# A change to a kernel

A Trainium2 kernel in raw Bass. Each change is traced through the code before it is run; then its result is given, and at the end why.

## The inputs

From the reference program:

~~~python
D_MODEL = 1024
BATCH = 1
SEQ = 256
DEPTH = 2
NSA_HEADS = 8
NSA_HEAD_DIM = 64
NSA_KV_HEADS = 2
NSA_GROUP = NSA_HEADS // NSA_KV_HEADS
NSA_WIDTH = NSA_HEADS * NSA_HEAD_DIM
KV_WIDTH = NSA_KV_HEADS * NSA_HEAD_DIM
CMP_LEN = 32
CMP_STRIDE = 16
CMP_HIDDEN = 256
SLC_LEN = 64
SLC_TOPN = 16
WINDOW = 512
Q_BLOCK = 128
RET_HEADS = 4
RET_HEAD_DIM = 128
RET_WIDTH = RET_HEADS * RET_HEAD_DIM
RET_CHUNK = 128
MEM_LEN = 256
MEM_HEADS = 4
MEM_HEAD_DIM = D_MODEL // MEM_HEADS
D_FF = 2816
EPS = 1e-6
NEG = -1e30
IN_SIZES = (NSA_WIDTH,
            KV_WIDTH, KV_WIDTH,
            KV_WIDTH, KV_WIDTH,
            KV_WIDTH, KV_WIDTH,
            NSA_HEADS * 3,
            RET_WIDTH, RET_WIDTH, RET_WIDTH, RET_WIDTH)
IN_WIDTH = sum(IN_SIZES)
IN_OFFSETS = tuple(int(o) for o in np.cumsum(IN_SIZES)[:-1])
CHUNK = 64
POOL_WIDTH = D_MODEL // 2
POOL_WINDOWS = (2, 4, 8, 16)
N_POOL_GROUPS = len(POOL_WINDOWS)
POOL_GROUP = POOL_WIDTH // N_POOL_GROUPS
HEAD_DIM = 64
def setup_inputs(seed=0):
    out = dict(first_inputs(seed))
    for name, value in second_inputs(seed + 1).items():
        if name != "x":
            out[name + "_2"] = value
    return out
def setup_inputs(seed=0):
    import zlib
    import numpy as np
    out = dict(_drawn_inputs(seed))
    spreads = {}
    factors = {'ffn1_post_g': 2.892,
     'ret_gn_g': 3.911,
     'xa_pre_g': 2.73,
     'ffn2_pre_g': 3.61,
     'ffn2_post_g': 4.885,
     'g_pre_mix_2': 3.092,
     'pool_scale_2': 5.69,
     'g_post_mix_2': 4.824,
     'g_pre_ffn_2': 4.545,
     'g_post_ffn_2': 5.03}
    for name, (base, spread) in spreads.items():
        noise = np.random.default_rng([zlib.crc32(name.encode()), seed]).standard_normal(out[name].shape)
        drawn = base * np.exp(spread * noise) if base else spread * noise
        out[name] = __import__('jax').numpy.asarray(drawn.astype(out[name].dtype))
    for name, factor in factors.items():
        out[name] = (out[name] * factor).astype(out[name].dtype)
    return out
~~~

## The kernel

This version passes the check below. Parts that the changes do not touch are left out, as marked.

~~~python
from contextlib import ExitStack
import numpy as np
import concourse.bass as bass
from concourse import mybir
F32 = mybir.dt.float32
F32R = mybir.dt.float32r
I32 = mybir.dt.int32
ALU = mybir.AluOpType
ACT = mybir.ActivationFunctionType
AX = mybir.AxisListType
T = 256
DM = 1024
# ... lines 13 to 24 left out
NSPLIT = 3
AHEAD = 2
NG = 2
NREG = 13312
# ... lines 29 to 34 stand in the diff
        self.n, self.value, self.counted = 0, {}, False
# ... lines 36 to 42 left out
    def at(self, *name):
        return self.sem, self.value[name] if self.counted else self.step
    def last(self):
# ... lines 46 to 49 left out
    def wait_ge(self, sem, value):
        if self.met.get(sem.name, 0) < value:
            self.met[sem.name] = value
            self.e.wait_ge(sem, value)
# ... lines 54 to 59 left out
def constants():
# ... lines 61 to 67 left out
    end = start + 31
# ... lines 69 to 108 left out
def weight_items(A):
# ... lines 110 to 113 left out
    for s, (kind, l, f) in enumerate(STAGES):
# ... lines 115 to 152 left out
        elif kind == "sparse":
            wi = A["w_in_2"][l, :, :]
            for k0, k1 in ((0, 3), (3, 6), (6, 8)):
                item(s, "index", rows(wi, k0, k1, 2048, 2632), k1 - k0, 584)
# ... lines 157 to 163 stand in the diff
            for j in range(18):
                if j < 16:
                    item(s, "ff1", rows(f1, 0, 8, 256 * j, 256 * j + 256), 8, 256)
                if j >= 2:
                    item(s, "ff2", rows(f2, 2 * j - 4, 2 * j - 2, 0, 1024), 2, 1024)
    return out
def gain_rows(A):
    out = []
    for s, (kind, l, f) in enumerate(STAGES):
# ... lines 173 to 177 left out
        name = {"ffn": f + "_pre_g", "hybrid": "mix_pre_g", "memory": "xa_pre_g", "sparse": "g_pre_mix_2",
                "relu": "g_pre_ffn_2"}[kind]
# ... lines 180 to 182 left out
            out.append(((s, "ret"), [(0, A["ret_gn_g"][l, :]), (512, A["nsa_out_g"][l, :])]))
    out.append(((12, "post"), [(0, A["g_post_ffn_2"][1, :])]))
    return out
def home_of(items):
    place, before = [], []
    taken = [None] * (NSPLIT + 1)
    own, outs = False, 0
    for i, ((s, tag, c), src, k, n) in enumerate(items):
        if tag == "q_r" and not own:
            own, outs = True, 0
        if own and tag == "w_out":
            outs += 1
            own = outs < 3
        p = min(range(NSPLIT if own else NSPLIT + 1), key=lambda j: -1 if taken[j] is None else taken[j])
        place.append(p)
        before.append(taken[p])
        taken[p] = i
    return place, before
def build(nc, A, out):
    ctx = ExitStack()
    with ctx:
# ... lines 204 to 207 left out
        RAW = sb("raw", NRAW * 2048)
# ... lines 209 to 221 left out
        R = sb("region", NREG)
# ... lines 223 to 226 left out
        PS = ctx.enter_context(nc.psum_tensor("ps", [128, 8, 512], F32))
# ... lines 228 to 255 left out
        R2 = {"ffn": R2F, "relu": R2F, "hybrid": R2H, "memory": R2M}
# ... lines 257 to 284 left out
        HN = R[:, 3072:4096].rearrange("p (m n) -> p m n", m=2)
        UP, UPB = PS[:, 0:2, 0:256], PS[:, 0:2, 256:512]
        GATE, GATEB = PS[:, 2:4, 0:256], PS[:, 2:4, 256:512]
# ... lines 288 to 294 stand in the diff
        kvT = R[:, 1024:2048]
# ... lines 296 to 337 left out
        U = R[:, 4352:5376]
# ... lines 339 to 347 left out
        sPT = [R[:, 5376:6400], R[:, 2048:3072]]
# ... lines 349 to 356 stand in the diff
        items = weight_items(A)
        number = {x[0]: i for i, x in enumerate(items)}
        place, before = home_of(items)
        homes = [(WHI[:, i * 2048:(i + 1) * 2048], WLO[:, i * 2048:(i + 1) * 2048]) for i in range(NSPLIT)]
# ... lines 361 to 383 left out
        def kind_of(s):
            return STAGES[s][0]
        FIRST = {"ffn": (("gate", 0), ("up", 0)), "relu": (("ff1", 0), ("ff1", 1)), "hybrid": (("v_r", 0), ("v_r", 1)),
                 "memory": (("wq", 0), ("wq", 1)), "sparse": (("index", 0), ("index", 1), ("index", 2))}
        BY_K = {"ffn": False, "relu": False, "hybrid": True, "memory": False, "sparse": True}
        def first_items(s):
            return [number[s, tag, c] for tag, c in FIRST[kind_of(s)]]
        def sync(e):
            q = Queue(e)
            def load(i):
                (s, tag, c), src, k, n = items[i]
                dst = raw_of(i).rearrange("p (k n) -> p k n", k=k)
                if i >= NRAW:
                    q.wait_ge(*dve.at("lo", i - NRAW))
                if tag != "q_n":
                    e.dma_start(dst, src).then_inc(*raw_in[i % NRAW].did(("raw", i)))
                    return
                for f in range(2):
                    for a in range(2):
                        c0 = 256 * a + 128 * c + 64 * f
                        o = dst[:, :, f * 128 + a * 64:f * 128 + a * 64 + 64]
                        e.dma_start(o, rows(src, 0, 8, c0, c0 + 64)).then_inc(*raw_in[i % NRAW].did(("raw", i)))
# ... lines 406 to 420 left out
        def gpsimd(e):
            q = Queue(e)
            def tt(o, a, b, op, *names):
                q.wait_ge(*pool.last())
                e.tensor_tensor(o, a, b, op).then_inc(*pool.did(*names))
# ... lines 426 to 460 left out
            def small_loads():
# ... lines 462 to 468 left out
                q.wait_ge(*pool.last())
                e.memset(SC[:, :], 0.0).then_inc(*pool.did(("sc",)))
                q.wait_ge(*pool.last())
                e.memset(PC[:, :], 0.0).then_inc(*pool.did(("pc",)))
            def ffn(s):
                relu = kind_of(s) == "relu"
                for j in range(2 if relu else 1, 15 if relu else 10):
                    if s == 0 and j == 1:
                        small_loads()
                    if s in (0, 4) and j == 5:
                        q.wait_ge(*dve.at("hidden", s, 0))
# ... lines 480 to 483 left out
                    q.wait_ge(*act.at("hidden_hi", s, j))
                    tt(HL[j % 2], H[:, j % 2, :], HH[j % 2].bitcast(F32), ALU.subtract, ("hidden", s, j))
            def hybrid(s):
                l = STAGES[s][1]
                q.wait_ge(*dve.at("hidden", s - 1, 10))
# ... lines 489 to 491 left out
                q.wait_ge(*pool.last())
# ... lines 493 to 522 left out
            def sparse(s):
                l = STAGES[s][1]
                q.wait_ge(*dve.at("hidden", s - 1, 15 if l else 10))
# ... lines 526 to 543 left out
                q.wait_ge(*pool.last())
# ... lines 545 to 549 left out
            q.wait_ge(*pool.last())
            e.memset(MHALF, -0.5).then_inc(*pool.did(("mhalf",)))
            q.wait_ge(*pool.last())
# ... lines 553 to 560 left out
        def scalar(e):
            q = Queue(e)
            at = {"split": 0}
            def put(o, i, f, *names, **kw):
                q.wait_ge(*act.last())
                e.activation(o, i, f, **kw).then_inc(*act.did(*names))
            def split_to(i):
                while at["split"] <= min(i, len(items) - 1):
                    n = at["split"]
                    at["split"] += 1
                    k, w = items[n][2:4]
                    raw, hi = raw_of(n), homes[place[n]][0]
                    q.wait_ge(*raw_in[n % NRAW].at("raw", n))
                    if before[n] is not None:
                        q.wait_ge(*pe.at("used", before[n]))
                    if place[n] == NSPLIT and memory_last(n) is not None:
                        q.wait_ge(*pe.at("used", memory_last(n)))
                    for h in range(2):
                        c = slice(h * k * w // 2, (h + 1) * k * w // 2)
                        put(hi[:, c], raw[:, c], ACT.Copy, ("hi", n, h))
            def take(s, tag, c, ahead=AHEAD):
                split_to(number[s, tag, c] + ahead)
            def square(o, i, ss, scale, *names):
                put(o, i, ACT.Square, *names, scale=scale, accum_out=ss)
# ... lines 585 to 590 stand in the diff
                    q.wait_ge(*pe.at("y", s - 1, m, n))
                    square(SQ[:, n * 512:n * 512 + 512], PS[:, 4 + 2 * m + n, :], pssq[:, 2 * m + n:2 * m + n + 1], scale, ("post_sq", s, m, n))
            def row_square(s, m):
                for h in range(2):
# ... lines 595 to 597 left out
                        q.wait_ge(*x_in[m].at("x", m))
# ... lines 599 to 614 stand in the diff
                    split_to(i1 + 1)
                halves(s, 1, 0, 2)
# ... lines 617 to 625 stand in the diff
                    q.wait_ge(*pe.at("first", s, m))
                    if relu:
                        q.wait_ge(*pool.at("r2", s, m))
                        put(G[:, m, :], PS[:, m, :], ACT.Relu, ("first_g", s, m), scale=r2[:, m:m + 1])
# ... lines 630 to 644 stand in the diff
                        z, zb = ff1_banks(j)
                        if j < 15:
                            put(Gv[j % 2], zb, ACT.Copy, ("zb", s, j))
                        take(s, "ff2", j - 2)
                    else:
# ... lines 650 to 659 left out
                        if j == 10:
                            split_to(number[s, "up", 10] + 3)
                        if j < 10:
                            take(s, "down", j - 1)
# ... lines 664 to 669 stand in the diff
                    put(HH[j % 2], H[:, j % 2, :], ACT.Copy, ("hidden_hi", s, j))
# ... lines 671 to 709 left out
            def hybrid(s):
                l = STAGES[s][1]
                for m in range(2):
                    q.wait_ge(*pe.at("first", s, m))
# ... lines 714 to 803 left out
            def memory(s):
# ... lines 805 to 808 left out
                def scores(c):
                    o = 2 * (c % 2)
                    q.wait_ge(*dve.at("ms_max", l, c))
                    for m in range(2):
                        put(mP[:, c, m, :], PS[:, c % 2, m * 256:(m + 1) * 256], ACT.Exp, ("ms_exp", l, c, m), scale=0.0625,
                            bias=nb[:, o + m:o + m + 1], accum_out=den[:, o + m:o + m + 1])
# ... lines 815 to 820 left out
                for m in range(2):
                    q.wait_ge(*pe.at("first", s, m))
# ... lines 823 to 843 left out
            def sparse(s):
                l = STAGES[s][1]
                def natural(banks, o, name):
                    q.wait_ge(*pe.at(name, l))
                    for m in range(2):
                        put(o[:, m * 512:(m + 1) * 512], PS[:, banks[m], :], ACT.Copy, (name, l) if m else (name, l, 0),
                            scale=r2[:, m:m + 1])
# ... lines 851 to 862 left out
                for m in range(2):
                    q.wait_ge(*pe.at("first", s, m))
# ... lines 865 to 879 left out
                q.wait_ge(*dve.at("score", l, 0))
# ... lines 881 to 884 left out
                natural((0, 1), V, "v")
                exps("s", l, 0, 128, sP, 1.0)
                exps("s", l, 1, 128, sP, 1.0)
# ... lines 888 to 895 stand in the diff
                exps("s", l, 2, 256, sP, 1.0)
                for a in range(2):
                    q.wait_ge(*pe.at("pooled", l, a))
# ... lines 899 to 913 stand in the diff
                {"ffn": ffn, "relu": ffn, "hybrid": hybrid, "memory": memory, "sparse": sparse}[kind_of(s)](s)
            for m in range(2):
                post_square(12, m)
        def vector(e):
            q = Queue(e)
            at = {"split": 0}
            def tt(o, a, b, op, *names):
                q.wait_ge(*dve.last())
                e.tensor_tensor(o, a, b, op).then_inc(*dve.did(*names))
            def ts(o, a, s1, s2, op0, op1=ALU.bypass, *names):
                q.wait_ge(*dve.last())
                e.tensor_scalar(o, a, s1, s2, op0, op1).then_inc(*dve.did(*names))
            def stt(o, a, s, b, op0, op1, *names):
                q.wait_ge(*dve.last())
                e.scalar_tensor_tensor(o, a, s, b, op0, op1).then_inc(*dve.did(*names))
            def cp(o, a, *names):
                q.wait_ge(*dve.last())
                e.tensor_copy(o, a).then_inc(*dve.did(*names))
            def red(o, a, op, *names):
                q.wait_ge(*dve.last())
                e.tensor_reduce(o, a, AX.X, op).then_inc(*dve.did(*names))
# ... lines 935 to 950 stand in the diff
# ... lines 951 to 953 left out
            def halves(s, m, half, bank):
                hi, lo = columns(ahv, m, half), columns(alv, m, half)
                q.wait_ge(*act.at("a_hi", s, m, half))
                tt(lo, PS[:, bank, :].rearrange("p (k n) -> p k n", k=4), hi.bitcast(F32), ALU.subtract, ("a", s, m, half))
# ... lines 958 to 971 left out
            def renew(s, m):
                q.wait_ge(*pool.at("post_root", s, m))
                for h in range(2):
                    c = tokens(m, h)
# ... lines 976 to 981 stand in the diff
# ... lines 982 to 984 left out
            def post(s, m):
                if s == 0:
                    q.wait_ge(*x_in[m].at("x", m))
# ... lines 988 to 1003 stand in the diff
                halves(s, 0, 1, 1)
                post(s, 1)
                mean_square(s, 0)
                split_to(i0 + 1)
# ... lines 1008 to 1018 left out
            def small_setup():
# ... lines 1020 to 1027 left out
                for n, shift in enumerate((0.0, 0.25 * TWO_PI)):
# ... lines 1029 to 1033 left out
                    ts(nrd, nrd, ROUND, None, ALU.subtract)
                    for c in (PI_A, PI_B, PI_C):
                        stt(ang, nrd, -c, ang, ALU.mult, ALU.add)
                    ts(ang, ang, shift, None, ALU.add)
# ... lines 1038 to 1043 stand in the diff
                    if relu:
                        tt(HN[:, m, :], G[:, m, :], G[:, m, :], ALU.mult, ("hn", s, m))
                    else:
                        stt(G[:, 2 + m, 0:256], G[:, m, 0:256], 1.0, PS[:, m, 0:256], ALU.add, ALU.mult)
# ... lines 1048 to 1064 stand in the diff
                            tt(Gv[j % 2], Gv[j % 2], z, ALU.add, ("ff1", s, j))
                            stt(Gv[j % 2], Gv[j % 2], 0.0, R2V, ALU.max, ALU.mult)
                        else:
                            q.wait_ge(*pe.at("ff1", s, j))
# ... lines 1069 to 1072 left out
                    else:
# ... lines 1074 to 1076 left out
                        take(s, "up", j)
                        q.wait_ge(*act.at("gb", s, j))
                        tt(Gv[j % 2], Gv[j % 2], GATE, ALU.add, ("gate", s, j))
                        tt(Gv[j % 2], Gv[j % 2], R2V, ALU.mult, ("gate_scaled", s, j))
# ... lines 1081 to 1087 stand in the diff
                        else:
                            take(s, "down", j - 1)
                            q.wait_ge(*act.at("ub", s, j))
                            tt(Gv[j % 2], Gv[j % 2], UP, ALU.add, ("up", s, j))
# ... lines 1092 to 1094 left out
                            positions()
# ... lines 1096 to 1101 stand in the diff
                take(s, "ff2" if relu else "down", 15 if relu else 10)
# ... lines 1103 to 1115 left out
            def hybrid(s):
                l = STAGES[s][1]
                take(s, "cmp", 0)
                q.wait_ge(*act.at("r2b", s))
# ... lines 1120 to 1210 left out
                for m in range(2):
                    for half in range(2):
                        hi, lo = columns(mhv, m, half), columns(mlv, m, half)
# ... lines 1214 to 1288 left out
            def memory(s):
                l = STAGES[s][1]
                def scores(c):
                    o = 2 * (c % 2)
                    q.wait_ge(*pe.at("ms", l, c))
                    red(mx[:, o:o + 2], PS[:, c % 2, :].rearrange("p (m n) -> p m n", m=2), ALU.max)
                    ts(nb[:, o:o + 2], mx[:, o:o + 2], -0.0625, None, ALU.mult, ALU.bypass, ("ms_max", l, c))
                    q.wait_ge(*act.at("ms_exp", l, c, 1))
                    rcp(den[:, o:o + 2], den[:, o:o + 2])
                    for m in range(2):
                        ts(mP[:, c, m, :], mP[:, c, m, :], den[:, o + m:o + m + 1], None, ALU.mult, ALU.bypass, ("ms", l, c, m))
                def outs(c):
                    q.wait_ge(*act.at("mo_hi", l, c))
                    hi, lo = ahv[:, 2 * c:2 * c + 2, :], alv[:, 2 * c:2 * c + 2, :]
# ... lines 1303 to 1307 left out
                q.wait_ge(*act.at("r2b", s))
# ... lines 1309 to 1324 left out
            def sparse(s):
# ... lines 1326 to 1332 left out
                def score(m):
# ... lines 1334 to 1339 left out
                def select(m):
                    w = 128 * (m + 1)
                    sc = SCO[:, m * 128:m * 128 + w]
                    for _ in range(8):
                        q.wait_ge(*dve.last())
                        e.max(top8, sc).then_inc(*dve.did())
                        q.wait_ge(*dve.last())
# ... lines 1347 to 1382 left out
                head(2)
# ... lines 1384 to 1406 stand in the diff
                {"ffn": ffn, "relu": ffn, "hybrid": hybrid, "memory": memory, "sparse": sparse}[kind_of(s)](s)
            for m in range(2):
                post(12, m)
        def tensor(e):
# ... lines 1411 to 1423 left out
            def weights(i):
                q.wait_ge(*dve.at("lo", i))
                return halves_of(i)
            def blocks(s, m, half, bank):
                for k in range(4):
                    c = m * DM + (half * 4 + k) * 128
                    turned(PS[:, bank, k * 128:(k + 1) * 128], XN[:, c:c + 128], 128, *([("a_turned", s, m, half)] if k == 3 else []))
            def turn_tokens(s, m, half):
                if s < 12:
                    q.wait_ge(*dve.at("xn", s, m, half))
                    blocks(s, m, half, 2 * m + half)
            def turn(s):
                it, by_k = first_items(s), BY_K[kind_of(s)]
                def scales():
                    for m in range(2):
                        q.wait_ge(*pool.at("r2", s, m))
                        turned(PS[:, 7, m * 128:(m + 1) * 128], r2[:, m:m + 1].broadcast_to([128, 128]), 128, *([("r2_turned", s)] if m else []))
                parts = [(i, n, kk) for i, n in enumerate(it) for kk in range(items[n][2])]
                def product(m, ahead):
                    for x, (i, n, kk) in enumerate(parts):
# ... lines 1444 to 1450 left out
                        hi, lo = weights(n)
# ... lines 1452 to 1454 left out
                        for o, c in outs:
                            names = []
                            if kk == nk - 1 and c.stop == w:
                                names = [("used", n)] if m else []
                                names += [("first", s, m)] if n == it[-1] else []
                            three(o, ahv[:, k, ms], alv[:, k, ms], hi[:, kk, c], lo[:, kk, c], k == 0, k == 7, *names)
                if s == 0:
# ... lines 1462 to 1469 stand in the diff
                    c = slice(f * 128, (f + 1) * 128)
                    three(o, hi[:, k, c], lo[:, k, c], xh[:, k, :], xl[:, k, :], k == 0, k == 7, *(names if k == 7 else ()))
            def up(s, tag, c, bank, *names, n=2):
                i = number[s, tag, c]
                hi, lo = weights(i)
                for f in range(n):
                    up_tile(hi, lo, f, bank, f, ahv, alv, *((("used", i), *names) if f == n - 1 else ()))
            def wide(i, f, bank, *names):
                hi, lo = weights(i)
                c = slice(f * 128, (f + 1) * 128)
                for k in range(8):
                    mm(PS[:, bank, :], hi[:, k, c], axv[:, k, :], k == 0, False)
                for k in range(8):
                    mm(PS[:, bank, 0:256], lo[:, k, c], ahv[:, k, :], False, k == 7, *(names if k == 7 else ()))
            def wide_pair(i, first, second, *names):
                wide(i, *first)
                wide(i, *second, ("used", i), *names)
            def narrow_pair(i, first, second, *names):
                hi, lo = weights(i)
                up_tile(hi, lo, *first, 0, ahv, alv)
                up_tile(hi, lo, *second, 0, ahv, alv, ("used", i), *names)
            def down_half(w, ah, al, m, kk, n, start, stop, *names):
                hi, lo = w
# ... lines 1493 to 1500 left out
            def last_downs(s, its, acts, waits, hook=None):
                for x, (i, m, kk, n) in enumerate(LAST):
# ... lines 1503 to 1508 left out
                    end = i == 1 and kk == 1
# ... lines 1510 to 1512 left out
            def eight(s, tag, order, waits, betweens=(), hook=None):
# ... lines 1514 to 1520 left out
                last_downs(s, its, acts, lambda i, m: waits(order[2 + i], m), hook)
            def turned_pair(src, bank, f0, *names):
                for f in range(2):
                    for m in range(2):
                        turned(PS[:, bank, f * 256 + m * 128:f * 256 + (m + 1) * 128], src[:, m, (f0 + f) * 128:(f0 + f + 1) * 128], 128,
                               *(names if (f, m) == (1, 1) else ()))
# ... lines 1527 to 1533 left out
                turned(PS[:, 2, 128:130], pos_row, 2, ("pos",))
# ... lines 1535 to 1557 stand in the diff
                        if j >= 2:
# ... lines 1559 to 1562 left out
                        if j == 1:
                            q.wait_ge(*dve.at("hn", s, 1))
# ... lines 1565 to 1567 left out
                            q.wait_ge(*dve.at("hidden", s, 0))
                            wide(i, 0, 0, ("used", i), ("up", s, 1))
                        else:
                            q.wait_ge(*dve.at("up", s, j - 1))
# ... lines 1572 to 1576 left out
                    if relu or j < 10:
                        q.wait_ge(*hidden(n))
# ... lines 1579 to 1582 left out
            def natural_part(s, tag, c, banks, w, *names):
                i = number[s, tag, c]
                hi, lo = weights(i)
                for kk in range(4):
                    k = 4 * c + kk
                    for m in range(2):
                        ms = slice(m * 128, (m + 1) * 128)
                        end = (("used", i), *names) if (kk, m) == (3, 1) else ()
                        three(PS[:, banks[m], 0:w], ahv[:, k, ms], alv[:, k, ms], hi[:, kk, :], lo[:, kk, :], k == 0, k == 7, *end)
            def natural(s, tag, banks, w, *names):
                for c in range(2):
                    natural_part(s, tag, c, banks, w, *(names if c else ()))
            def memory_piece(s, p):
                l = STAGES[s][1]
                if p < 8:
                    c, f = p // 2, p % 2
                    i = number[s, "wk", c]
                    hi, lo = weights(i)
# ... lines 1601 to 1606 left out
                hi, lo = weights(i)
# ... lines 1608 to 1610 left out
                for kk in range(4):
                    k = 4 * c + kk
                    end = (("memory", l, p), *([("used", i)] if m else [])) if kk == 3 else ()
                    three(PS[:, 3, :], mhv[:, k, ms], mlv[:, k, ms], hi[:, kk, :], lo[:, kk, :], k == 0, k == 7, *end)
            def hybrid(s):
# ... lines 1616 to 1731 left out
                def scores(u):
                    m, g, br = HUNITS[u]
                    w, b = 128 * (m + 1), 4 + 2 * (u % 2)
                    if u >= 2:
                        q.wait_ge(*dve.at("h_shift", l, u - 2, 3))
                    elif u == 1:
                        q.wait_ge(*dve.at("ret_centred", l))
                    for i in range(4):
                        mm(PS[:, b + i // 2, (i % 2) * 256:(i % 2) * 256 + w], qT[g * 64:g * 64 + 64, i, m * 128:(m + 1) * 128],
                           kvv[g * 64:g * 64 + 64, 2 * br, 0:w], True, True, *([("h_scores", l, u)] if i == 3 else []))
# ... lines 1742 to 1784 left out
            def memory(s):
                l = STAGES[s][1]
                def scores(c):
                    q.wait_ge(*(dve if c >= 2 else act).at("mq", l, c))
                    if c >= 2:
                        q.wait_ge(*act.at("ms_exp", l, c - 2, 1))
                    for m in range(2):
                        for k in range(2):
                            mm(PS[:, c % 2, m * 256:(m + 1) * 256], mqv[:, 2 * c + k, m * 128:(m + 1) * 128], mkv[:, 2 * c + k, :], k == 0, k == 1,
                               *([("ms", l, c)] if (m, k) == (1, 1) else []))
# ... lines 1795 to 1821 left out
                hi, lo = weights(i)
                up_tile(hi, lo, 0, 3, 0, ahv, alv)
                scores(0)
                up_tile(hi, lo, 1, 3, 1, ahv, alv, ("used", i), ("mq", l, 3))
# ... lines 1826 to 1839 left out
            def sparse(s):
# ... lines 1841 to 1854 left out
                def scores(u):
                    m, g = SUNITS[u]
                    w, b = 128 * (m + 1), SBANK[u]
                    for i in range(4):
                        r, c = slice((i % 2) * 64, (i % 2) * 64 + 64), (i // 2) * 256
                        mm(PS[:, b + i % 2, c:c + w], sqT[r, 2 * g + i // 2, m * 128:(m + 1) * 128], skT[r, 2 * g + i // 2, 0:w], True, True,
                           *([("s_scores", l, u)] if i == 3 else []))
# ... lines 1862 to 1868 left out
                def values(u):
# ... lines 1870 to 1874 left out
                    for i in range(4):
                        h = 4 * g + 2 * (i % 2) + i // 2
# ... lines 1877 to 1890 stand in the diff
                q.wait_ge(*pool.at("ik_rope", l))
# ... lines 1892 to 1906 left out
                natural_part(s, "v", 1, (0, 1), 512, ("v", l))
                q.wait_ge(*act.at("index", l, 1))
                q.wait_ge(*act.at("skT", l, 1))
# ... lines 1910 to 1925 stand in the diff
                        o = PS[:, MEANBANK[a], (g % 2) * 256:(g % 2) * 256 + 256]
# ... lines 1927 to 1958 stand in the diff
                {"ffn": ffn, "relu": ffn, "hybrid": hybrid, "memory": memory, "sparse": sparse}[kind_of(s)](s)
# ... lines 1960 to 1989 left out
~~~

## The check

Each version is built for the chip and then run in the instruction-level simulator with its race detector on. The run must end, and the outputs must be finite and agree with the reference within bounds. A version can fail by a data race, a semaphore race, a deadlock, NaN or inf, wrong values, a read of memory that it has not written, or a refusal by the build. The simulator fills memory that was never written with NaN and refuses most reads of bytes that still belong to an earlier tile. The race detector takes semaphore waits and drains, with what follows from them, as order. Queue order serves between TensorE's matmuls and transposes, except in the row-tile case below; on another engine it does not order a compute instruction's write after an earlier compute instruction's read, whatever the distance. It also counts as data races, when nothing orders them, two engines on one PSUM bank and 32-partition quadrant, reads included; two matmuls from different row tiles of one tiling mode into one bank and quadrant; and two Pool instructions in which different Q7 cores both read or both write the same 16 partitions, the cores being counted from each operand's start partition. A wait on an engine's compute instruction covers its earlier compute instructions. Most reads of SBUF or PSUM bytes last written under another tensor's name are refused, padding included.

## Change 1, to the kernel above

~~~diff
--- before.py
+++ after.py
@@ -29,6 +29,7 @@
 LAST = tuple((0, m, kk, n) for m in range(2) for kk in range(2) for n in range(2))
 LAST = LAST[:4] + tuple((1, 0, kk, n) for n in range(2) for kk in range(2)) + LAST[4:] + tuple(
     (1, 1, kk, n) for n in range(2) for kk in range(2))
+OUT2 = (2, 3, 0, 1)
 class Done:
     def __init__(self, sem, step=1):
         self.sem, self.step = sem, step
@@ -157,7 +158,7 @@
             for tag, c0, n in (("q", 512, 512), ("k", 1024, 512), ("v", 1536, 512), ("u", 0, 512)):
                 for c in range(2):
                     item(s, tag, rows(wi, 4 * c, 4 * c + 4, c0, c0 + n), 4, n)
-            for c in range(4):
+            for c in OUT2:
                 item(s, "w_out2", rows(A["w_out_2"][l, :, :], 2 * c, 2 * c + 2, 0, 1024), 2, 1024)
         else:
             f1, f2 = A["w_ff1_2"][l, :, :], A["w_ff2_2"][l, :, :]
@@ -288,7 +289,7 @@
         Gv = [G[:, i, :].rearrange("p (f n) -> p f n", f=2) for i in range(4)]
         Hv = [H[:, i, :].rearrange("p (f n) -> p f n", f=2) for i in range(2)]
         def ff1_banks(j):
-            return (UP, UPB) if j % 2 else (GATE, GATEB)
+            return (GATE, GATEB) if j % 2 else (UP, UPB)
         HH = [HHI[:, i * 512:(i + 1) * 512] for i in range(2)]
         HL = [HLO[:, i * 512:(i + 1) * 512] for i in range(2)]
         qT = R[:, 0:1024].rearrange("p (k n) -> p k n", k=4)
@@ -349,8 +350,8 @@
         RL = [R[:, 6656:7680].rearrange("p (b a n) -> p b a n", b=4, a=2),
               R[:, 11136:13184].rearrange("p (b a n) -> p b a n", b=4, a=2)]
         SUNITS = [(m, g) for m in range(2) for g in range(2)]
-        SBANK, STURN, SVALUE = (4, 6, 6, 0), ((2,), (3,), (2, 3), (2, 3)), (4, 4, 0, 1)
-        MEANBANK, POOLBANK, TILEBANK = (5, 2), (3, 5), (2, 1)
+        SBANK, STURN, SVALUE = (4, 6, 6, 0), ((0,), (1,), (2, 3), (2, 3)), (4, 4, 0, 1)
+        MEANBANK, POOLBANK, TILEBANK = (6, 7), (2, 3), (5, 1)
         cosv = COS.rearrange("p (m j) -> p m j", m=2)
         sinv = SIN.rearrange("p (m j) -> p m j", m=2)
         rt = [XN[:, i * 144:(i + 1) * 144] for i in range(4)]
@@ -585,6 +586,9 @@
             def halves(s, m, half, bank, *names):
                 q.wait_ge(*pe.at("a_turned", s, m, half))
                 put(columns(ahv, m, half), PS[:, bank, :].rearrange("p (k n) -> p k n", k=4), ACT.Copy, ("a_hi", s, m, half))
+            def scales(s):
+                q.wait_ge(*pe.at("r2_turned", s))
+                put(R2[kind_of(s)], PS[:, 7, 0:256], ACT.Copy, ("r2b", s))
             def post_square(s, m, columns=(0, 1)):
                 scale = 1.0 / (32.0 * TIMES[s])
                 for n in columns:
@@ -599,16 +603,18 @@
                     square(SQ[:, h * 512:h * 512 + 512], X[:, tokens(m, h)], xssq[:, 2 * m + h:2 * m + h + 1], 1.0 / 32, ("pre_sq", s, m, h))
             def turn(s):
                 i0, i1 = first_items(s)[-2:]
-                if s:
+                if s == 0:
+                    split_to(0)
+                elif kind_of(s - 1) != "sparse":
                     post_square(s, 0)
-                else:
-                    split_to(0)
                 halves(s, 0, 0, 0)
                 if s:
                     post_square(s, 1, (0,))
                 halves(s, 0, 1, 1)
                 if s:
                     post_square(s, 1, (1,))
+                if s:
+                    split_to(i0 + 1)
                 row_square(s, 0)
                 split_to(i0 + 1)
                 if s:
@@ -617,9 +623,8 @@
                 halves(s, 1, 1, 3)
                 row_square(s, 1)
                 split_to(i1 + 1)
-                if kind_of(s) != "sparse":
-                    q.wait_ge(*pe.at("r2_turned", s))
-                    put(R2[kind_of(s)], PS[:, 7, 0:256], ACT.Copy, ("r2b", s))
+                if kind_of(s) not in ("sparse", "relu"):
+                    scales(s)
             def ffn(s):
                 relu = kind_of(s) == "relu"
                 for m in range(2):
@@ -630,15 +635,18 @@
                     else:
                         q.wait_ge(*pool.at("r2h", s, m))
                         put(G[:, m, 0:256], PS[:, m, 0:256], ACT.Tanh, ("first_g", s, m), scale=r2h[:, m:m + 1])
+                if relu:
+                    scales(s)
+                    split_to(first_items(s)[-1] + 2)
                 def first_hidden(i):
                     q.wait_ge(*pe.at("first_turned", s, i))
-                    put(HH[i], PS[:, i, :], ACT.Copy, ("hidden_hi", s, i))
+                    put(HH[i], PS[:, 2 + i if relu else i, :], ACT.Copy, ("hidden_hi", s, i))
                 for j in range(2 if relu else 1, 16 if relu else 11):
                     if relu:
-                        take(s, "ff1", j)
                         if j == 2:
                             first_hidden(0)
                             first_hidden(1)
+                        take(s, "ff1", j)
                         if j >= 4:
                             q.wait_ge(*dve.at("h", s, j - 2))
                         q.wait_ge(*pe.at("ff1", s, j))
@@ -664,6 +672,8 @@
                             q.wait_ge(*pe.at("up", s, j))
                             q.wait_ge(*dve.at("silu", s, j))
                             put(Gv[j % 2], UPB, ACT.Copy, ("ub", s, j))
+                    if j == 15:
+                        split_to(number[s, "ff2", 15] + 1)
                     q.wait_ge(*dve.at("h", s, j))
                     if j >= 2:
                         q.wait_ge(*pe.at("down", s, j - 2))
@@ -888,8 +898,9 @@
                 turned(0)
                 turned(1)
                 take(s, "u", 1)
-                natural((0, 1), U, "u")
-                q.wait_ge(*dve.at("score", l, 1))
+                take(s, "w_out2", 0)
+                natural((2, 3), U, "u")
+                halves(s + 0.5, 0, 1, TILEBANK[0])
                 for a in range(2):
                     q.wait_ge(*pe.at("means", l, a))
                     put(DT[:, a * 512:a * 512 + 512], PS[:, MEANBANK[a], :], ACT.Copy, ("means", l, a))
@@ -899,15 +910,13 @@
                     for g in (2 * a, 2 * a + 1):
                         put(ahv[:, g, :], PS[:, POOLBANK[a], (g % 2) * 256:(g % 2) * 256 + 256], ACT.Copy,
                             ("pooled", l, g), scale=PSC[:, l * 4 + g:l * 4 + g + 1])
-                halves(s + 0.5, 0, 1, TILEBANK[0])
+                take(s, "w_out2", 1)
                 turned(2)
                 exps("s", l, 3, 256, sP, 1.0)
-                take(s, "w_out2", 0)
                 turned(3)
-                take(s, "w_out2", 1)
-                split_to(number[s, "w_out2", 1] + 3)
+                post_square(s + 1, 0)
+                take(s, "w_out2", 2)
                 halves(s + 0.5, 1, 1, TILEBANK[1])
-                take(s, "w_out2", 2)
                 take(s, "w_out2", 3)
             for s in range(12):
                 turn(s)
@@ -935,16 +944,15 @@
             def rcp(o, a, *names):
                 q.wait_ge(*dve.last())
                 e.reciprocal(o, a).then_inc(*dve.did(*names))
-            def split_to(i):
-                while at["split"] <= min(i, len(items) - 1):
-                    n = at["split"]
+            def split_to(i, halves=2):
+                while at["split"] < 2 * min(i, len(items) - 1) + halves:
+                    n, h = at["split"] // 2, at["split"] % 2
                     at["split"] += 1
                     k, w = items[n][2:4]
                     raw, (hi, lo) = raw_of(n), homes[place[n]]
-                    for h in range(2):
-                        c = slice(h * k * w // 2, (h + 1) * k * w // 2)
-                        q.wait_ge(*act.at("hi", n, h))
-                        tt(lo[:, c], raw[:, c], hi[:, c].bitcast(F32), ALU.subtract, *([("lo", n)] if h else []))
+                    c = slice(h * k * w // 2, (h + 1) * k * w // 2)
+                    q.wait_ge(*act.at("hi", n, h))
+                    tt(lo[:, c], raw[:, c], hi[:, c].bitcast(F32), ALU.subtract, *([("lo", n)] if h else []))
             def take(s, tag, c, ahead=AHEAD):
                 split_to(number[s, tag, c] + ahead)
             def gain_here(s, which):
@@ -976,6 +984,8 @@
                     stt(X[:, c], XN[:, c], r1[:, m:m + 1], X[:, c], ALU.mult, ALU.add, ("x", s, m, h))
                     if s < 12:
                         weighted(s, m, h)
+                        if m and not h:
+                            split_to(first_items(s)[-1] if kind_of(s) == "sparse" else 0)
             def weighted(s, m, h):
                 g, c = gain_here(s, "pre"), tokens(m, h)
                 names = [("xn", s, m, h)]
@@ -988,16 +998,19 @@
                     weighted(s, m, 0)
                     weighted(s, m, 1)
                     return
+                weigh(s, m)
+                renew(s, m)
+            def weigh(s, m):
                 post_weigh(s, m, 0)
                 post_var(s, m)
                 post_weigh(s, m, 1)
-                renew(s, m)
             def mean_square(s, m):
                 q.wait_ge(*act.at("pre_sq", s, m, 1))
                 ts(qm[:, m:m + 1], xssq[:, 2 * m:2 * m + 1], xssq[:, 2 * m + 1:2 * m + 2], EPS, ALU.add, ALU.add, ("q", s, m))
             def turn(s):
                 i0, i1 = first_items(s)[-2:]
-                post(s, 0)
+                if not s or kind_of(s - 1) != "sparse":
+                    post(s, 0)
                 if s == 0:
                     split_to(0)
                 halves(s, 0, 0, 0)
@@ -1038,6 +1051,8 @@
                     ts(ang, ang, 3.14159, -3.14159, ALU.min, ALU.max, ("angle", n))
             def ffn(s):
                 relu = kind_of(s) == "relu"
+                if relu:
+                    split_to(first_items(s)[-1] + 2)
                 q.wait_ge(*act.at("r2b", s))
                 for m in range(2):
                     q.wait_ge(*act.at("first_g", s, m))
@@ -1048,17 +1063,17 @@
                         stt(HN[:, m, 0:256], G[:, 2 + m, 0:256], r2h[:, m:m + 1], PS[:, m, 256:512], ALU.mult, ALU.mult, ("hn", s, m))
                 def first_hidden(i):
                     q.wait_ge(*act.at("hidden_hi", s, i))
-                    tt(HL[i], PS[:, i, :], HH[i].bitcast(F32), ALU.subtract, ("hidden", s, i))
+                    tt(HL[i], PS[:, 2 + i if relu else i, :], HH[i].bitcast(F32), ALU.subtract, ("hidden", s, i))
                 def slot_free(j):
                     if j >= (4 if relu else 3):
                         q.wait_ge(*pool.at("hidden", s, j - 2))
                 for j in range(2 if relu else 1, 16 if relu else 11):
                     hf = H[:, j % 2, :]
                     if relu:
-                        take(s, "ff1", j)
                         if j == 2:
                             first_hidden(0)
                             first_hidden(1)
+                        take(s, "ff1", j)
                         z, zb = ff1_banks(j)
                         if j < 15:
                             q.wait_ge(*act.at("zb", s, j))
@@ -1081,7 +1096,6 @@
                         q.wait_ge(*act.at("g", s, j))
                         stt(G[:, 2 + j % 2, :], G[:, 2 + j % 2, :], 1.0, G[:, j % 2, :], ALU.add, ALU.mult, ("silu", s, j))
                         if j == 10:
-                            split_to(number[s, "up", 10] + 3)
                             slot_free(j)
                             q.wait_ge(*pe.at("up", s, j))
                             stt(Hv[j % 2], Gv[2 + j % 2], 0.5, UP, ALU.mult, ALU.mult, ("h", s, j))
@@ -1096,6 +1110,7 @@
                         if s == 0 and j == 3:
                             small_setup()
                     if j == (15 if relu else 10):
+                        split_to(number[s, "ff2", 15] + 1 if relu else number[s, "up", 10] + 3, halves=2 if relu else 1)
                         q.wait_ge(*act.at("hidden_hi", s, j))
                         tt(HL[j % 2], hf, HH[j % 2].bitcast(F32), ALU.subtract, ("hidden", s, j))
                 take(s, "ff2" if relu else "down", 14 if relu else 9)
@@ -1384,23 +1399,24 @@
                 out(0)
                 out(1)
                 take(s, "u", 0)
+                halves(s + 0.5, 0, 1, TILEBANK[0])
                 take(s, "u", 1)
+                take(s, "w_out2", 0)
                 for a in range(2):
                     for g in (2 * a, 2 * a + 1):
                         q.wait_ge(*act.at("pooled", l, 2 * a + 1))
                         stt(alv[:, g, :], PS[:, POOLBANK[a], (g % 2) * 256:(g % 2) * 256 + 256], PSC[:, l * 4 + g:l * 4 + g + 1],
                             ahv[:, g, :].bitcast(F32), ALU.mult, ALU.subtract, ("pooled", l, g))
-                halves(s + 0.5, 0, 1, TILEBANK[0])
                 head(3)
+                take(s, "w_out2", 1)
                 turned(2)
-                take(s, "w_out2", 0)
                 out(2)
                 turned(3)
-                take(s, "w_out2", 1)
-                split_to(number[s, "w_out2", 1] + 3)
+                weigh(s + 1, 0)
+                renew(s + 1, 0)
+                take(s, "w_out2", 2)
                 out(3)
                 halves(s + 0.5, 1, 1, TILEBANK[1])
-                take(s, "w_out2", 2)
                 take(s, "w_out2", 3)
             for s in range(12):
                 turn(s)
@@ -1462,8 +1478,16 @@
                     turn_tokens(0, 0, 0)
                     turn_tokens(0, 0, 1)
                 count = len(parts)
-                product(0, {count * 11 // 16: lambda: turn_tokens(s, 1, 0), count * 7 // 8: lambda: turn_tokens(s, 1, 1)})
-                product(1, {count - 1: scales} if kind_of(s) != "sparse" else {})
+                ahead = [{}, {}]
+                if kind_of(s) != "sparse":
+                    ahead[1][count - 1] = scales
+                ahead[0][count * 3 // 4 if by_k else 11] = lambda: turn_tokens(s, 1, 0)
+                if by_k:
+                    ahead[1][0] = lambda: turn_tokens(s, 1, 1)
+                else:
+                    ahead[0][14] = lambda: turn_tokens(s, 1, 1)
+                for m in range(2):
+                    product(m, ahead[m])
             def up_tile(hi, lo, f, bank, half, xh, xl, *names):
                 o = PS[:, bank, half * 256:(half + 1) * 256]
                 for k in range(8):
@@ -1535,23 +1559,28 @@
             def ffn(s):
                 relu = kind_of(s) == "relu"
                 def first_hidden(i):
-                    turned_pair(HN, i, 2 * i, ("first_turned", s, i))
+                    turned_pair(HN, 2 + i if relu else i, 2 * i, ("first_turned", s, i))
                 def hidden(n):
                     if n < (2 if relu else 1) or n == (15 if relu else 10):
                         return dve.at("hidden", s, n)
                     return pool.at("hidden", s, n)
                 for j in range(2 if relu else 1, 16 if relu else 11):
                     if relu:
-                        q.wait_ge(*dve.at("hn", s, 1))
                         if j >= 4:
                             q.wait_ge(*dve.at("ff1", s, j - 2))
                         elif j == 3:
                             q.wait_ge(*dve.at("hidden", s, 1))
-                        b = 0 if j % 2 else 2
-                        (wide_pair if j < 15 else narrow_pair)(number[s, "ff1", j], (0, b), (1, b + 1), ("ff1", s, j))
+                        b = 2 if j % 2 else 0
                         if j == 2:
+                            i = number[s, "ff1", 2]
+                            q.wait_ge(*act.at("first_g", s, 0))
+                            wide(i, 0, b)
+                            q.wait_ge(*dve.at("hn", s, 1))
                             first_hidden(0)
                             first_hidden(1)
+                            wide(i, 1, b + 1, ("used", i), ("ff1", s, 2))
+                        else:
+                            (wide_pair if j < 15 else narrow_pair)(number[s, "ff1", j], (0, b), (1, b + 1), ("ff1", s, j))
                         n = j - 2
                         i = number[s, "ff2", n]
                     else:
@@ -1877,14 +1906,14 @@
                         for k in range(m + 1):
                             mm(PS[:, SVALUE[u], o * 256 + i * 64:o * 256 + (i + 1) * 64], sPT[o][:, (k * 4 + i) * 128:(k * 4 + i + 1) * 128],
                                V[:, k * 512 + h * 64:k * 512 + (h + 1) * 64], k == 0, k == m, *([("s_values", l, u)] if (i, k) == (3, m) else []))
-                def out_part(c, m, first):
-                    i = number[s, "w_out2", c]
+                def out_part(x, m, first=False, last=False, ahead={}):
+                    i, c = number[s, "w_out2", x], OUT2[x]
                     w = weights(i)
-                    order = [(kk, n) for n in range(2) for kk in range(2)] if c == 3 else [(kk, n) for kk in range(2) for n in range(2)]
-                    for x, (kk, n) in enumerate(order):
-                        if c == 3 and m and x % 2:
-                            turn_tokens(s + 1, 0, x // 2)
-                        end = c == 3 and kk == 1
+                    order = [(kk, n) for n in range(2) for kk in range(2)] if last else [(kk, n) for kk in range(2) for n in range(2)]
+                    for p, (kk, n) in enumerate(order):
+                        if p in ahead:
+                            ahead[p]()
+                        end = last and kk == 1
                         down_half(w, ahv[:, 2 * c:2 * c + 2, :], alv[:, 2 * c:2 * c + 2, :], m, kk, n, first and kk == 0, end,
                                   *([("used", i)] if m and kk and n else []), *([("y", s, m, n)] if end else []))
                 natural(s, "q", (2, 3), 512, ("q", l))
@@ -1910,16 +1939,19 @@
                 scores(0)
                 scores(1)
                 q.wait_ge(*act.at("v", l))
-                natural_part(s, "u", 0, (0, 1), 512)
+                natural_part(s, "u", 0, (2, 3), 512)
                 turn_scores(0)
                 turn_scores(1)
                 q.wait_ge(*dve.at("s_shift", l, 1, 1))
                 scores(2)
                 values(0)
                 values(1)
-                natural_part(s, "u", 1, (0, 1), 512, ("u", l))
+                natural_part(s, "u", 1, (2, 3), 512, ("u", l))
+                scores(3)
+                q.wait_ge(*dve.at("s_out", l, 1))
+                blocks(s + 0.5, 0, 1, TILEBANK[0])
                 q.wait_ge(*act.at("u", l))
-                scores(3)
+                q.wait_ge(*dve.at("s_shift", l, 2, 1))
                 q.wait_ge(*region_in.at("pool", l))
                 for a in range(2):
                     for g in (2 * a, 2 * a + 1):
@@ -1927,32 +1959,30 @@
                         mm(o, U[:, g * 128:(g + 1) * 128], PM[:, g * 384:g * 384 + 256], True, False)
                         mm(o[:, 128:256], U[:, 512 + g * 128:512 + (g + 1) * 128], PM[:, g * 384 + 256:g * 384 + 384], False, True,
                            *([("means", l, a)] if g % 2 else []))
+                q.wait_ge(*dve.at("a", s + 0.5, 0, 1))
+                out_part(0, 0, first=True)
                 for a in range(2):
                     q.wait_ge(*act.at("means", l, a))
                     for g in (2 * a, 2 * a + 1):
                         mm(PS[:, POOLBANK[a], (g % 2) * 256:(g % 2) * 256 + 256], WP[:, g * 128:(g + 1) * 128], DT[:, g * 256:(g + 1) * 256], True,
                            True, *([("pooled", l, a)] if g % 2 else []))
-                q.wait_ge(*act.at("means", l, 1))
-                q.wait_ge(*dve.at("s_out", l, 1))
-                blocks(s + 0.5, 0, 1, TILEBANK[0])
+                out_part(1, 0)
                 q.wait_ge(*dve.at("pooled", l, 3))
-                out_part(0, 0, True)
-                q.wait_ge(*dve.at("a", s + 0.5, 0, 1))
+                out_part(2, 0)
                 turn_scores(2)
-                out_part(1, 0, False)
+                out_part(2, 1, first=True)
                 q.wait_ge(*dve.at("s_shift", l, 3, 1))
                 values(2)
                 turn_scores(3)
-                out_part(0, 1, True)
+                out_part(3, 0, last=True)
                 values(3)
-                out_part(1, 1, False)
-                out_part(2, 0, False)
-                q.wait_ge(*dve.at("s_out", l, 3))
-                blocks(s + 0.5, 1, 1, TILEBANK[1])
-                out_part(3, 0, False)
+                def last_tile():
+                    q.wait_ge(*dve.at("s_out", l, 3))
+                    blocks(s + 0.5, 1, 1, TILEBANK[1])
+                out_part(3, 1, ahead={2: last_tile})
                 q.wait_ge(*dve.at("a", s + 0.5, 1, 1))
-                out_part(2, 1, False)
-                out_part(3, 1, False)
+                out_part(0, 1)
+                out_part(1, 1, last=True, ahead={1: lambda: turn_tokens(s + 1, 0, 0), 3: lambda: turn_tokens(s + 1, 0, 1)})
             q.wait_ge(*const_in["ident"].at("in"))
             for s in range(12):
                 turn(s)
~~~

### Trace

1. Hunks in order.
- OUT2 = (2,3,0,1) is new, and the `w_out2` items are emitted in that order.
- `ff1_banks` parity is swapped.
- Sparse PSUM banks: STURN becomes (0),(1); MEANBANK (6,7); POOLBANK (2,3); TILEBANK (5,1).
- Scalar: `scales` helper, `turn` reordered, relu first tiles on banks 2,3, an early split at j 15; in sparse, U from banks 2,3, the halves moved, `post_square(s + 1, 0)` added, takes moved.
- Vector: `split_to` counts halves, `weigh` is separated from `renew`, an early split in `renew`, stage end split moved, sparse order changed.
- Tensor: `ahead` dictionaries, relu order, `out_part` rewritten, sparse order changed.

2. `turn` on TensorE. For 16 parts the token turns stay at 11 and 14 (16*11//16 and 16*7//8). For `by_k` with 8 parts they move from 5 and 7 to 6 of m=0 and 0 of m=1. These write banks 2 and 3. Are those ready? `turn_tokens` waits `xn`. On ScalarE, `split_to(i0 + 1)` now precedes `halves(s,1,...)`. It waits only on homes of earlier items, about four back, which belong to the preceding stage's end. TensorE issues those uses before its `turn(s)`. No cycle is visible there. The inner lines of `product` are left out.

3. VectorE half counter. With `halves=2` the bound is 2*i+2, so both halves of items 0..i are done. With `halves=1` it is 2*i+1, the first half of item i only; a later call does the second and names `lo`. For ffn, ScalarE calls `split_to(up 10 + 3)` at j 10 before `hidden_hi` 10, so VectorE's wait for the hi half can be met. Closed by the `if j == 10:` line on ScalarE.

4. Relu banks. For j=2 TensorE uses b=0: banks 0,1. G is read from banks m by `first_g`; `wide(i,0,0)` waits `first_g` 0, and `wide(i,1,1)` follows `hn` 1. `first_hidden` writes 2,3 after `hn`. j=3 uses b=2 after `hidden` 1. GATE is banks 2:4, UP is 0:2, agreeing with the new `ff1_banks`. Consistent.

5. Sparse banks, TensorE order. Scores 0 use 4,5; scores 1 use 6,7; U goes to 2,3; turns 0 and 1 go to 0 and 1 after `act.at("v", l)`. Scores 2 use 6,7 after `s_shift` 1. Tile 0 goes to 5 after `s_out` 1. Means go to 6,7 after `s_shift` 2. Pooled goes to 2,3 after `act.at("u", l)`. `out_part(0, 0, first=True)` writes 4,5 after `a` of tile 0. `out_part(2, 1, first=True)` writes 6,7, whose means were read before `pooled`. Turns 2,3 use 2,3 after `pooled` 3. Values 2 use bank 0 after `s_shift` 3. On these lines the banks hold together.

6. Accumulation. For m=0 the x order is 0,1,2,3, start at x=0, `last=True` at x=3. For m=1 it is 2,3,0,1, start at x=2, `last=True` at x=1. All four c values are covered once each. `end` is tied to kk=1, the last product of each column in the n-outer order. Sums are complete.

7. Which instruction marks each weight used? `*([("used", i)] if m and kk and n else [])` fires only in the m=1 call. Thus item x=2 is released first, then x=3, then x=0 in `out_part(0, 1)`, then x=1. Formerly x=0 and x=1 of m=1 were finished before the last tile. Question: does any weight split require x=0 released before that point?

8. Homes. `home_of` picks the home with the oldest item among NSPLIT+1 = 4, once `own` has ended at the third hybrid `w_out`. So the choice is round robin there, and item n has `before[n]` = n-4. If the three-home case still held, the distance would be 3, which only brings the wait nearer. Let W be the number of `w_out2` 0. Items W..W+3 are the four outputs. The next item is W+4, first of the next stage: `gain_rows`, with `"hidden", s - 1, 15 if l else 10`, indicates sparse followed by relu, so it is `ff1` 0. The kind does not alter the distance: `before[W+4]` = W. The list order is the emission order and the number is the position counted within the tag, as `number[s, "w_out2", x]` with `c = OUT2[x]` uses it.

9. ScalarE near the sparse end runs: `turned(3)`, `post_square(s + 1, 0)`, `take(s, "w_out2", 2)`, `halves(s + 0.5, 1, 1, TILEBANK[1])`, `take(s, "w_out2", 3)`. AHEAD is 2, so `take(...,2)` is `split_to(W+4)`. Earlier takes reach W+2 (x=0) and W+3 (x=1), so item W+4 is first split here. It executes `q.wait_ge(*pe.at("used", before[n]))`, that is `used` of W, before the last-tile halves.

10. TensorE: `used` of W comes from `out_part(0, 1)`. Before it stands `q.wait_ge(*dve.at("a", s + 0.5, 1, 1))`. VectorE's `halves(s + 0.5, 1, 1, ...)` emits that `a` after `q.wait_ge(*act.at("a_hi", s, m, half))`. That `a_hi` is ScalarE's instruction after the blocked `take`. The cycle is ScalarE take 2 → TensorE `out_part(0, 1)` → VectorE `a` → ScalarE `a_hi`, which sits behind take 2 in the same queue.

11. Does a second path break it? VectorE makes it tighter: `take(s, "w_out2", 2)` precedes `out(3)`, and waits `act.at("hi", W+4, 0)`, which ScalarE cannot produce. Then `s_out` 3 never comes, and TensorE stops earlier, inside `last_tile` at p=2 of `out_part(3, 1)`. Nothing before those waits marks W used: `out_part(0, 0)` has m=0. Could the wait be dropped through `met`? Counts of one engine rise in issue order, and nothing beyond `used` W has been waited for, since it is issued later on TensorE than everything ScalarE has needed (`y` s,0 from `out_part(3, 0)`).

12. In the previous version the same target was requested by `split_to(number[s, "w_out2", 1] + 3)` before the tile halves, yet `out_part(0, 1, True)` stood ahead of the last tile, so the wait could be met. The reorder removed that.

13. Remaining places: at j 15 in relu, `split_to(ff2 15 + 1)` needs the item four back, `ff1` 15 (ff1 15, ff2 13, ff2 14, ff2 15, next). TensorE uses it before `down` needs `hidden` 15, so this closes.

14. Weighing: banks and sums agree, and no race was found on the printed lines. The cycle at the first sparse stage is certain on every schedule, because it depends only on queue order and fixed waits. The forecast is a stop with ScalarE waiting for `used` of `w_out2` 0.

Verdict before the run: it deadlocks (chance of passing: 3 in 100).

### Result

The version deadlocked.

~~~text
DeadlockException: Deadlock detected!
simulate(): machine quiescent with 40 timeline(s) still parked — deadlock:
  core 0 I-1126: parked on SemWait { wait: SyncWait { sync_type: semaphore, id: 102, ant_name: Some("dve_done"), wait_mode: sem_ge_imm, wait_value: Some(1314), wait_reg: None }, receive_overhead_ns: 8 }
  core 0 I-17708: parked on SemWait { wait: SyncWait { sync_type: semaphore, id: 102, ant_name: Some("dve_done"), wait_mode: sem_ge_imm, wait_value: Some(1307), wait_reg: None }, receive_overhead_ns: 29 }
~~~

## Trying a fix

Steps 9 to 11 found the cycle. The `dve_done` waits for 1307 (I-17708) and 1314 (I-1126) fit `s_out` 3 on TensorE and, likely, a Pool wait seven counts later. Both queues must split `w_out2` 0 + 4 only after the last tile's `halves`.

~~~diff
--- before.py
+++ after.py
@@ -916,6 +916,6 @@
                 turned(3)
                 post_square(s + 1, 0)
+                halves(s + 0.5, 1, 1, TILEBANK[1])
                 take(s, "w_out2", 2)
-                halves(s + 0.5, 1, 1, TILEBANK[1])
                 take(s, "w_out2", 3)
             for s in range(12):
@@ -1415,7 +1415,7 @@
                 weigh(s + 1, 0)
                 renew(s + 1, 0)
-                take(s, "w_out2", 2)
                 out(3)
                 halves(s + 0.5, 1, 1, TILEBANK[1])
+                take(s, "w_out2", 2)
                 take(s, "w_out2", 3)
             for s in range(12):
~~~

`out(3)` now waits for no new weight, so the last tile, `a_hi` and `a` follow, `out_part(0, 1)` marks its weight used, and both takes can run. `take` 3 then needs `out_part(1, 1)`, whose token turns need only the earlier `renew`. Every home wait stays. The risk is a race or refusal in the reordered sparse banks, or in the early `renew` and `SQ` writes, which the stop hid. Chance of passing: 77 in 100.

The patched version passed the check.

The patch cures the cycle: the run confirms that moving the two takes suffices, though the patched version was not run on a chip. "Both queues must split" later holds only for this choice of homes and this output order. The Pool reading of 1314, marked "likely", rests on left-out lines. The message prints two of the 40 parked timelines and names no engine, so that 1307 is `s_out` 3 and that ScalarE stops at `used` of W come from the trace. Given up is the split of item W+4 ahead of the last tile. No hunk was tested alone.

## Why change 1 failed

The rule comes from the code: a weight home is refilled only after `pe.at("used", before[n])`, and each engine issues its program in order. Before the change, the m=1 call that releases W needed nothing queued behind the refill.

A chip would hang too: the waits are real semaphore waits, and the Trainium skill's page on debugging hangs lists unsatisfiable waits as a cause.

The trace in hindsight. The forecast was right. Steps 7 to 11 decided it. Step 8 is loose in its support: "`gain_rows`, with `"hidden", s - 1, 15 if l else 10`" is a wait in the Pool `sparse`, and it shows which stage precedes sparse, not which follows; the distance of four does not need it. Step 2's "now precedes" is loose: a `split_to(i0 + 1)` already stood ahead of `halves(s, 1, 0, 2)`, and the added one comes before `row_square(s, 0)`. Its "It waits only on homes of earlier items" is false: `split_to` also waits on `raw_in` for the item itself, which does not touch the verdict. Step 8's four-home state and step 2's reading of `product` rest partly on left-out lines. The patched version keeps the bank assignments and accumulation order of steps 5 and 6, so those closings stand.

To carry over. When a change moves the last use of a recycled buffer, or the refill that waits for it, recompute which refill waits on which release, and check that the release does not need, directly or through other engines, work queued behind that refill.
